# A change to a kernel

A Trainium2 kernel in raw Bass. Each change is traced through the code before it is run; then its result is given, and at the end why.

## The inputs

From the reference program:

~~~python
D_MODEL = 1024
BATCH = 1
SEQ = 256
DEPTH = 2
GRID_W = 64
CTX_LEN = 256
MIX_WIDTH = D_MODEL
A_WIDTH = MIX_WIDTH // 2
B_WIDTH = MIX_WIDTH - A_WIDTH
SHORT_CONV_W = 3
CONFORMER_CONV_W = 31
AB_IN = 3 * A_WIDTH + 2 * B_WIDTH
C_HEAD_DIM = 64
C_V_DIM = 2 * C_HEAD_DIM
C_HEADS = (MIX_WIDTH // 2) // C_V_DIM
C_QK = C_HEADS * 2 * C_HEAD_DIM
C_V = C_HEADS * C_V_DIM
HY_WIDTH = MIX_WIDTH - C_V
CD_IN = 2 * C_QK + C_V + 3 * HY_WIDTH
Q_BLOCK = 128
ROPE_THETA = 10000.0
HY_BANDS = 16
HY_EMB = 2 * HY_BANDS + 1
HY_ORDER = 64
HY_MIN_DECAY = math.log(1e-2) / 1.5
HY_MAX_DECAY = math.log(1e-2) / 0.3
N_EXPERTS = 16
EXPERT_FF = 1024
EC_CAPACITY = 2
NORM_EPS = 1e-6
SUBLN_EPS = 1e-5
NA_HEADS = 8
NA_HEAD_DIM = 64
NA_WIN_ROWS = 8
NA_WIN_COLS = 16
NA_QCOL_BLOCK = NA_WIN_COLS
NA_KCOL_BLOCK = 2 * NA_WIN_COLS
SW_HEADS = 8
SW_KV_HEADS = 2
SW_HEAD_DIM = 64
SW_WINDOW = 128
SW_BLOCK = 128
REL_BUCKETS = 32
REL_MAX_DIST = 128
D_FF = 2816
N_BRANCHES = 2
EPS = 1e-6
NEG = -1e30
def setup_inputs(seed=0):
    out = dict(first_inputs(seed))
    for name, value in second_inputs(seed + 1).items():
        if name != "x":
            out[name + "_2"] = value
    return out
def setup_inputs(seed=0):
    import zlib
    import numpy as np
    out = dict(_drawn_inputs(seed))
    spreads = {}
    factors = {'conv_b_bias': 7.278,
     'ln_b_g': 2.731,
     'ln_b_b': 8.0,
     'g_q': 4.969,
     'g_k': 5.701,
     'lam_q2': 8.0,
     'lam_k2': 6.277,
     'g_subln': 3.351,
     'hf_b1': 3.569,
     'hf_freq': 4.902,
     'hf_b2': 2.731,
     'mix_norm_2': 3.719,
     'b_gate_2': 8.0,
     'na_q_norm_2': 8.0,
     'na_k_norm_2': 8.0,
     'na_rpb_2': 4.141,
     'sw_q_norm_2': 8.0,
     'sw_k_norm_2': 8.0,
     'sw_sink_2': 8.0,
     't5_rel_table_2': 8.0}
    for name, (base, spread) in spreads.items():
        noise = np.random.default_rng([zlib.crc32(name.encode()), seed]).standard_normal(out[name].shape)
        drawn = base * np.exp(spread * noise) if base else spread * noise
        out[name] = jnp.asarray(drawn.astype(out[name].dtype))
    for name, factor in factors.items():
        out[name] = (out[name] * factor).astype(out[name].dtype)
    return out
~~~

## The kernel

This version passes the check below. Parts that the changes do not touch are left out, as marked.

~~~python
import math
import numpy as np
import concourse.bass as bass
from concourse import mybir
F32 = mybir.dt.float32
ACT = mybir.ActivationFunctionType
ALU = mybir.AluOpType
AX = mybir.AxisListType
P = 128
D = 1024
KB = D // P
T = 256
NS = 2
TT = T // P
# ... lines 15 to 21 left out
FB = FF // P
GRID = 64
ROWS = T // GRID
NA_H, SW_H, DH = 8, 8, 64
# ... lines 26 to 31 left out
SLOTS, SLOT = 14, 2048
# ... lines 33 to 36 left out
    at, out = 0, {}
# ... lines 38 to 100 left out
def middle_constants():
    f32 = np.float32
    inv = (f32(10000.0) ** (-np.arange(16, dtype=f32) / f32(16))).astype(f32)
# ... lines 104 to 129 left out
    def up(self, key=None, steps=1):
        self.n += steps * self.unit
        if key is not None:
            assert key not in self.table, key
            self.table[key] = self.n
        return self.sem, steps * self.unit
    def at(self, key):
        return self.sem, 1 if self.known is None else self.known[key]
# ... lines 138 to 142 left out
    def wait_ge(self, sem, value):
        if value > self.seen.get(sem.name, 0):
            self.seen[sem.name] = value
            self.eng.wait_ge(sem, value)
class Box:
    pass
def chunk_plan(a):
# ... lines 150 to 178 left out
    for n, (kind, j) in enumerate(AB_STEPS):
        if n >= FIRST_STEPS:
            step(kind, j)
        for l, pair, q in AB_QUARTERS[n] if n >= FIRST_STEPS else []:
# ... lines 183 to 194 left out
    def ada_section(l, sec):
        for q in range(KB // 2):
            add(("ada_section", l, sec, q), a["w_ada"][l, 2 * P * q:2 * P * (q + 1), D * sec:D * sec + D])
# ... lines 198 to 205 left out
    def ffn(l, n):
        gate, up, down = (a[f"ffn{n}_w_{x}_2"][l] for x in ("gate", "up", "down"))
        for c in range(FB // 2):
            add(("gate", l, n, c), gate[:, 256 * c:256 * c + 256])
            add(("up", l, n, c), up[:, 256 * c:256 * c + 256])
        for c in range(FB // 2):
# ... lines 212 to 218 stand in the diff
                add(("branch", l, n, c), w[l][:, 512 * c:512 * c + 512])
        for c in range(KB // 2):
# ... lines 221 to 226 left out
_QUARTERS = [(l, pair, q) for l, pair in ((0, 1), (0, 2), (1, 0)) for q in range(KB // 2)]
# ... lines 228 to 234 left out
FIRST_BANK, TURN_BANK = 6, 7
# ... lines 236 to 242 left out
MIX_GROUPS = (("qa", 0, 1), ("ka", 2, 3), ("qs", 6, 7), ("va", 4, 5))
GROUPS = {"ffn1": FB // 2, "ffn2": FB // 2, "mix": len(MIX_GROUPS)}
# ... lines 245 to 273 left out
        for c, (_, src, k) in enumerate(plan[i:i + n]):
            to[:, c] = src.reshape(k, P, -1).transpose(1, 0, 2).reshape(P, SLOT)
    return out.reshape(-1)
def memory(nc):
# ... lines 278 to 289 left out
        at = top[0]
# ... lines 291 to 300 left out
    M.ring = [hold(f"ring{s}", 2 * SLOT) for s in range(SLOTS // 2)]
    M.H, M.U = hold("hidden", NS, KB, T), hold("normed", NS, KB, T)
# ... lines 303 to 318 left out
    at = far.at
# ... lines 320 to 326 left out
    ab.rinv, ab.mean, ab.GI = c("ab_rinv", 512), c("ab_mean", 512), c("ab_gate_in", 512)
# ... lines 328 to 334 left out
    ab.sum = c("ab_ln_sum", 512)
    ab.first_sq = ab.Y.rearrange("p (s i) n -> p s i n", s=NS)
    ab.ones = ab.mean[:, 0:P]
# ... lines 338 to 341 left out
        S = NS - l
# ... lines 343 to 346 left out
        m.root, m.rinv = c(f"moe{l}_root", 8), c(f"moe{l}_rinv", 8)
# ... lines 348 to 355 left out
        at = -(-third.at // 8) * 8
# ... lines 357 to 370 left out
    chunk = lambda name, at: put(name, arena + 4 * at, SLOT)
# ... lines 372 to 382 left out
    cd.Q, cd.K, cd.V = c("cd_q", HEADS, T), c("cd_k", HEADS, NS * T), c("cd_v", NS * TT, HEADS * P)
    cd.PROD, cd.GO, cd.UT = c("cd_product", JB, T), c("cd_gate_out", JB, T), c("cd_product_t", TT, AW)
    cd.sq, cd.rinv = c("cd_squares", 2, 512), c("cd_rinv", 512)
# ... lines 386 to 388 left out
    cd.root, cd.tinv = c("cd_root", NS * TT), c("cd_token_rinv", NS * TT)
# ... lines 390 to 393 left out
    M.squares = {"moe0": ab.sq, "moe1": m.SG.rearrange("p (n t) -> p n t", n=2), "cd": cd.sq}
# ... lines 395 to 405 left out
    y.rinv = put("late_rinv", modulation, T)
    cut = lambda at, *shape: gates[:, at:at + math.prod(shape)].rearrange(
        f"p ({' '.join('abc'[:len(shape)])}) -> p {' '.join('abc'[:len(shape)])}", **dict(zip("abc", shape)))
    y.US, y.C1, y.C2, y.C22 = cut(0, 4, 4, P), cut(2048, 2, T), cut(2560, 2, T), gates[:, 3072:3072 + T]
    y.sg, y.first = cut(3328, 2, T), ctx_u[:, 1792:1792 + T]
    y.back = [gates[:, 2048 + 512 * i:2560 + 512 * i] for i in range(4)]
# ... lines 412 to 418 left out
    y.KS, y.KSX = heads[:, 12 * T:13 * T], heads[:, 13 * T:14 * T]
    y.VA = heads[:, 14 * T:18 * T].rearrange("p (t n) -> p t n", t=TT)
    y.VS = heads[:, 18 * T:19 * T].rearrange("p (t n) -> p t n", t=TT)
# ... lines 422 to 428 stand in the diff
    y.PT = [spare[:, 1024 + 512 * n:1536 + 512 * n].rearrange("p (k q) -> p k q", k=TT) for n in range(2)]
    y.t1 = [y.KA[:, 2 * n:2 * n + 2, :] for n in range(2)]
    y.g8, y.stats = [M.small[:, 2 * l:2 * l + 2] for l in range(LAYERS)], M.small[:, 16:16 + 16 * 8]
    y.rinv_t, y.rinv_8 = M.small[:, 144:144 + TT], M.small[:, 146:146 + TT]
    y.head_sums, y.head_roots = ([M.small[:, at + 16 * i:at + 16 * i + 16] for i in range(2)] for at in (160, 192))
# ... lines 434 to 438 left out
def turned_of(M, l, pair):
    return M.ada_turned[:, (3 * l + pair) % 2, :].rearrange("p (c j s) -> p c j s", c=4, j=4)
# ... lines 441 to 450 left out
        at = VEC[name][0] + i
# ... lines 452 to 454 left out
    at, n = KEPT[name]
# ... lines 456 to 458 left out
        at = LVEC[name][0] + i
# ... lines 460 to 464 left out
def part_of(y, t, r):
    return ((y.C1[:, 0, :], y.C2[:, 1, :]), (y.C2[:, 0, :], y.C22))[t][r]
# ... lines 467 to 475 left out
    S = Box()
    S.tensor = Signal(nc, "tensor_done", known)
    S.scalar = Signal(nc, "scalar_done", known)
    S.vector = Signal(nc, "vector_done", known)
    S.pool = Signal(nc, "pool_done", known)
    S.chunk = Signal(nc, "chunk_free", known)
    S.landed = [Signal(nc, f"landed{s}", known, 16) for s in range(SLOTS + 12)]
    S.into = {n: Signal(nc, f"in_{n}", known, 16) for n in
              ("vectors", "kept", "x", "ctx", "filter", "decay", "dft", "middle", "idft", "layers", "late", "sw_bias", "na_bias")}
    S.distance = Signal(nc, "out_distance", known, 16)
    S.sent = Signal(nc, "out_sent", known, 16)
    return S
class Ring:
    def __init__(self, plan, M, S):
        self.plan, self.S = plan, S
        self.index = {name: i for i, (name, _, _) in enumerate(plan)}
        self.first = {i + c: i for i, n in transfers(plan) for c in range(n)}
# ... lines 493 to 495 left out
        at = lambda *name: self.index[name] // 2
        come = self.come = [at("expert", 0, 0, 0, 0) + 1, at("expert", 1, 0, 0, 0) + 3]
        go = [at("expert", 0, NE // 2, 0, 0), at("gate", 0, 1, 0)]
        waiting, self.place, self.before = list(range(own)), {}, {}
# ... lines 500 to 512 left out
        at = i % 2
# ... lines 514 to 517 left out
        before = self.before[i // 2]
# ... lines 519 to 530 left out
    def free(self, name, n=1):
        assert self.S.chunk.n + n == self.index[name] + 1, (name, self.S.chunk.n, self.index[name])
        return self.S.chunk.up(name, n)
# ... lines 534 to 536 left out
def sync_program(nc, a, out, M, S, ring):
# ... lines 538 to 549 left out
    for i, n in transfers(ring.plan):
# ... lines 551 to 555 left out
        if ring.to_be_free(i, n):
            sp.wait_ge(S.chunk.sem, ring.to_be_free(i, n))
# ... lines 558 to 564 left out
        half, t = QUARTERS[p]
# ... lines 566 to 570 left out
KEYS_BANK = 6
def tensor_program(nc, M, S, ring):
    pe = Engine(nc.tensor)
    done, V, A, I = S.tensor, S.vector, S.scalar, S.into
    vec, bank = vec_of(M), M.banks
    ident, ones, halves, swap = (kept_of(M, n) for n in ("ident", "ones", "halves", "rope_swap"))
    U = M.U
    def mm(o, lhsT, rhs, start, stop):
        return nc.tensor.matmul(o, lhsT, rhs, start=start, stop=stop, skip_group_check=True)
# ... lines 580 to 598 left out
    def ada_part(l, pair, q, used=None):
# ... lines 600 to 627 left out
        _, (b, at), row, _ = section_of(M, sec)
# ... lines 629 to 737 left out
        def product(b, tile, half, ks=range(KB)):
# ... lines 739 to 774 left out
        for n, (kind, j) in enumerate(AB_STEPS):
# ... lines 776 to 807 left out
    def moe(l):
# ... lines 809 to 904 left out
        def back(g, n):
# ... lines 906 to 979 left out
    def mixer_cd():
# ... lines 981 to 1037 left out
        def values_in(s, t, between=None):
# ... lines 1039 to 1048 left out
            ins.then_inc(*(ring.free(names[1], 2) if (s, t) == (0, TT - 1) else done.up(("v", s, t))))
        def short_conv(c, n):
# ... lines 1051 to 1058 left out
            ins.then_inc(*ring.free(name))
# ... lines 1060 to 1081 left out
        def sub_sum(h):
            pe.wait_ge(*A.at(("sub_square", h)))
            mm(bank[5][:, T:2 * T], ones, cd.Y[:, h, :], True, True).then_inc(*done.up(("sub_sum", h)))
# ... lines 1085 to 1145 left out
    def distance_bias():
        y = M.late
        pe.wait_ge(*I["late"].at("all"))
        pe.wait_ge(*A.at(("ffn1", 0, "hidden", 1)))
        mm(bank[TURN_BANK][0:SW_H, :], y.table, y.hot, True, True).then_inc(*done.up("distance"))
    def layer(l, rest):
        y = M.late
        def wait_gained(name, half, tokens, k=3):
            for t in tokens if by_quarters(l, name) else ():
                pe.wait_ge(*V.at((name, l, "gained", half, t)))
            if not by_quarters(l, name):
                pe.wait_ge(*V.at((name, l, "gained", (4 * half + k) | 1)))
        def raw(half, t):
            return lambda k: U[:, 0, 4 * half + k, P * t:P * t + P]
# ... lines 1160 to 1163 left out
        def group(tag, c, squares, between=None, after_x=None, after_z=None, after_w=None):
            names = columns_of(l, tag, c)
            gate, up, tw = ring.tile(names[0]), ring.tile(names[1]), y.TW[c % 2]
            first, (x, z, w) = bank[first_bank(c)], (bank[b] for b in PRODUCTS[c % 2])
            def s(i):
                pe.wait_ge(*V.at((tag, l, "s", i)))
                return lambda k: y.US[:, i, k, :]
            def t(i):
# ... lines 1172 to 1178 stand in the diff
                pe.wait_ge(*A.at((tag, l, "first", c - 1)))
            product(first[:, 0:T], raw(0, 0), gate[:, 0:4]).then_inc(*done.up((tag, l, "first", c)))
            if c >= 2:
                pe.wait_ge(*V.at((tag, l, "x", c - 2)))
            product(x[:, T:2 * T], s(1), t(1))
            product(x[:, 0:T], raw(1, 0), gate[:, 4:8]).then_inc(*done.up((tag, l, "x", c)))
            if after_x:
# ... lines 1186 to 1192 stand in the diff
            if after_z:
                after_z(c - 1)
            if c >= 2:
                pe.wait_ge(*V.at((tag, l, "w", c - 2)))
            product(w[:, 0:T], raw(1, 1), t(3))
            pe.wait_ge(*ring.landed(names[1]))
            product(w[:, T:2 * T], s(3), up[:, 4:8]).then_inc(*ring.free(names[1], 2))
            if after_w:
                after_w(c - 1)
        def first_group(tag, names, gate, up, first, x, z, w, s, t, squares, between):
# ... lines 1203 to 1214 left out
            if by_quarters(l, tag):
                before, lb = stage_before(l, tag)
                pe.wait_ge(*V.at((before, lb, "back", 3)))
# ... lines 1218 to 1220 left out
            elif (l, tag) == (0, "ffn1"):
# ... lines 1222 to 1233 left out
            pe.wait_ge(*ring.landed(names[1]))
            product(w[:, T:2 * T], s(3), up[:, 4:8]).then_inc(*ring.free(names[1], 2))
# ... lines 1236 to 1243 stand in the diff
            def turned(c):
                pe.wait_ge(*V.at((tag, l, "hid", c)))
                pe.wait_ge(*(A.at((tag, l, "hidden", c - 1)) if c else A.at((tag, l, "root"))))
                if (l, n, c) == (0, 1, 2):
                    pe.wait_ge(*A.at("distance"))
                for j in range(2):
                    for t in range(TT):
                        ins = turn(bank[TURN_BANK][:, T * j + P * t:T * j + P * t + P], y.hid[:, t, P * j:P * j + P])
                ins.then_inc(*done.up((tag, l, "turned", c)))
            groups = GROUPS[tag]
            for c in range(groups):
                if (l, n, c) == (0, 1, 3):
                    distance_bias()
                group(tag, c, squares, between, after_x=turned)
# ... lines 1258 to 1277 left out
            def quarter_turned(i):
                pe.wait_ge(*V.at((tag, l, "back", i)))
# ... lines 1280 to 1285 left out
            for c in range(last):
# ... lines 1287 to 1295 left out
                ins.then_inc(*ring.free(("down", l, n, c)))
# ... lines 1297 to 1299 left out
            for what in DOWN:
# ... lines 1301 to 1304 left out
                if what == "S4 B22":
                    ins.then_inc(*ring.free(("down", l, n, groups - 1), 2))
# ... lines 1307 to 1313 left out
        rest = ffn(1, y.sq8_heads if l else y.sq8, rest)
        mixer_2(l, group, rest)
        return ffn(2, y.sq8_heads)
    def mixer_2(l, group, rest):
        y = M.late
        def heads_turned(r):
            def turn_heads(c):
                what = MIX_GROUPS[c][0]
                pe.wait_ge(*V.at(("head_normed", l, what, r)))
# ... lines 1323 to 1351 stand in the diff
            tile = ring.tile(name)
            b = VALUES_BANK[n % 2]
            pe.wait_ge(*ring.landed(name))
            pe.wait_ge(*(V.at(("gate", l, n - 2)) if n >= 2 else V.at(("mix", l, "w", GROUPS["mix"] - 1))))
            for k in range(KB):
                ins = mm(bank[b][:, 0:T], tile[:, k, P * half:P * half + P], U[:, 0, k, :], k == 0, k == KB - 1)
            ins.then_inc(*(ring.free(name) if half else done.up(("gate", l, n))))
        def heads_of(m):
            kind, blk = divmod(m, NA_H // 2)
            return kind, blk, [(h, DH * (h % 2)) for h in (2 * blk, 2 * blk + 1)]
        def scores(m):
            kind, blk, heads = heads_of(m)
            pe.wait_ge(*(V.at(("ks_swapped", l)) if kind else A.at(("head", l, "ka", 1))))
            pe.wait_ge(*V.at(("biased", l, m - 1, 1) if m else ("mix", l, "z", 2)))
            for t in range(TT):
                for b, (h, p0) in enumerate(heads):
                    q = (y.QS if kind else y.QA)[p0:p0 + DH, blk, P * t:P * t + P]
                    if kind:
                        k = (y.KS if (h // 4) == h % 2 else y.KSX)[p0:p0 + DH, :]
                    else:
                        k = y.KA[p0:p0 + DH, blk, :]
# ... lines 1373 to 1381 left out
                        ins = turn(bank[2 + i][:, T * k + P * t:T * k + P * t + P], y.SC[i][:, t, P * k:P * k + P])
                ins.then_inc(*done.up(("turned_2", l, m, i)))
# ... lines 1384 to 1393 stand in the diff
                for i, (h, p0) in enumerate(heads):
                    v = y.VS[:, k, DH * (h // 4):DH * (h // 4) + DH] if kind else y.VA[:, k, DH * h:DH * h + DH]
                    ins = mm(bank[6][p0:p0 + DH, 0:T], v, y.PT[i][:, k, :], k == 0, k == TT - 1)
            ins.then_inc(*done.up(("values_2", l, m)))
        def branch(p, n):
# ... lines 1399 to 1410 left out
            ins.then_inc(*(ring.free(name, 4) if last else done.up(("branch", l, p, n))))
        pairs = NA_H
        for m in range(pairs):
            if m:
                turned(m - 1)
            scores(m)
            gates(2 * m)
# ... lines 1418 to 1425 stand in the diff
        branch(1, 0)
        branch(0, 1)
# ... lines 1428 to 1431 left out
        for c in range(KB // 2):
# ... lines 1433 to 1441 left out
            ins.then_inc(*ring.free(name))
# ... lines 1443 to 1446 left out
    rest = None
    for l in range(LAYERS):
        rest = layer(l, rest)
    rest()
def scalar_program(nc, a, M, S, ring):
    act = Engine(nc.scalar)
    done, V, TE, I = S.scalar, S.vector, S.tensor, S.into
    vec, bank = vec_of(M), M.banks
    H, U = M.H, M.U
    MAIN, SUB = M.eps[:, 0:1], M.eps[:, 1:2]
    def load(name, dst, src, key=None):
        nc.scalar.dma_start(dst, src).then_inc(*I[name].up(key))
    def root(key, o, total, scale, eps):
        nc.scalar.activation(o, total, ACT.Sqrt, bias=eps, scale=scale).then_inc(*done.up(key))
# ... lines 1461 to 1466 left out
    def ada_row(l, pair):
        act.wait_ge(*S.chunk.at(("ada", l, pair, 1, KB // 2 - 1)))
        nc.scalar.copy(M.ada_row, bank[ADA_BANKS[l, pair][0]][:, :]).then_inc(*done.up(("ada_row", l, pair)))
    def ada_turned(l, pair):
        act.wait_ge(*TE.at(("ada_turn", l, pair)))
        if 3 * l + pair >= 2:
            act.wait_ge(*V.at(("ada",) + divmod(3 * l + pair - 2, 3)))
        nc.scalar.copy(turned_of(M, l, pair), bank[ADA_BANKS[l, pair][1]][:, :].rearrange("p (c j m) -> p c j m", c=4, j=4)[:, :, :, 0:NS]).then_inc(*done.up(("ada_turned", l, pair)))
    def section_row(sec):
        act.wait_ge(*S.chunk.at(("ada_section", 1, sec, KB // 2 - 1)))
        b, _, row, _ = section_of(M, sec)
# ... lines 1478 to 1480 left out
        _, (b, at), _, turned = section_of(M, sec)
# ... lines 1482 to 1492 left out
    def mixer_ab():
# ... lines 1494 to 1496 left out
        table = lambda n, function: nc.scalar.activation(ab.GI[:, n:n + 1], MAIN, function).then_inc(*done.up())
# ... lines 1498 to 1504 left out
        for i in range(JB):
            nc.scalar.activation(ab.first_sq[:, 0, i, :], flat(H[:, 0, 2 * i:2 * i + 2, :]), ACT.Square).then_inc(*done.up(("ab", "square", 0, i)))
        table(1, ACT.Sqrt)
        for s in range(NS):
            act.wait_ge(*TE.at(("ab", "sum", s)))
            root(("ab", "root", s), ab.rinv[:, s * T:s * T + T], bank[5 - s][:, 0:T], 1.0 / D, MAIN)
        turned = M.ada_turned[:, 0, :].rearrange("p (c j s) -> p c j s", c=KB // 2, j=4)
        for c in range(KB // 2):
            act.wait_ge(*(TE.at(("ada_column", c)) if c else S.chunk.at(("ada_columns", 1, 0))))
# ... lines 1514 to 1517 left out
            for k in (2 * c, 2 * c + 1):
                act.wait_ge(*V.at(("ab", "scaled", k, 1)))
                nc.scalar.activation(U[:, 1, k, :], U[:, 1, k, :], ACT.Identity, bias=M.MOD[:, 0, 0, k, 1:2],
                                     scale=M.FOLD[:, 0, 0, k, 1:2]).then_inc(*done.up(("ab", "normed", k)))
# ... lines 1522 to 1533 left out
        for n, (kind, j) in enumerate(AB_STEPS):
# ... lines 1535 to 1549 left out
        for j in range(JB):
# ... lines 1551 to 1553 left out
            nc.scalar.activation(ab.sq[:, j % 2, :] if j else ab.sum, ab.Z[:, j, :], ACT.Square).then_inc(*done.up(("ln_square", j)))
# ... lines 1555 to 1557 left out
        for j in range(JB):
            act.wait_ge(*V.at(("whitened", j)))
            nc.scalar.activation(ab.Y[:, JB + j, :], ab.Z[:, j, :], ACT.Silu, bias=vec("ln_b_b", j),
                                 scale=vec("ln_b_g", j)).then_inc(*done.up(("y_b", j)))
# ... lines 1562 to 1567 left out
        before = k - 3 if own else k - 2
# ... lines 1569 to 1643 left out
    def mixer_cd():
# ... lines 1645 to 1676 left out
        def short_conv(c, n):
            i = CONVS.index((c, n))
            act.wait_ge(*S.chunk.at(("in_cd", conv_chunk(c, n))))
# ... lines 1680 to 1691 left out
        def values(h):
            act.wait_ge(*TE.at(("values", h)))
            nc.scalar.activation(cd.Y[:, h, :], bank[5][:, 0:T], ACT.Square).then_inc(*done.up(("sub_square", h)))
# ... lines 1695 to 1728 left out
    def layer(l):
        y = M.late
        def squares(name, to, before):
            for p in range(KB // 2):
                act.wait_ge(*before(p))
                if by_quarters(l, name):
                    half, t = QUARTERS[p]
                    part = lambda x: x[:, 4 * half:4 * half + 4, P * t:P * t + P]
                    nc.scalar.activation(part(to), part(y.h0), ACT.Square).then_inc(*done.up((name, l, "square", p)))
                    continue
                nc.scalar.activation(to[:, 2 * p:2 * p + 2, :], y.h0[:, 2 * p:2 * p + 2, :], ACT.Square).then_inc(*done.up((name, l, "square", p)))
        def ffn(n):
            tag = f"ffn{n}"
            groups = FB // 2
            def turned(c):
                act.wait_ge(*TE.at((tag, l, "turned", c)))
                nc.scalar.copy(flat(y.HID[:, 2 * c:2 * c + 2, :]), bank[TURN_BANK][:, :]).then_inc(*done.up((tag, l, "hidden", c)))
            for c in range(groups):
# ... lines 1747 to 1750 left out
                if c == 0:
                    act.wait_ge(*TE.at((tag, l, "sum")))
                    root((tag, l, "root"), y.rinv_t, bank[TURN_BANK][:, 0:TT], 1.0 / D, MAIN)
                if (l, n, c) == (0, 1, 3):
                    act.wait_ge(*TE.at("distance"))
                    nc.scalar.copy(y.dist[0:SW_H, :], bank[TURN_BANK][0:SW_H, :]).then_inc(*done.up("distance"))
# ... lines 1757 to 1766 left out
                else:
                    act.wait_ge(*V.at((tag, l, "inverse")))
                for t, key in enumerate(("x", "w")):
                    act.wait_ge(*V.at((tag, l, key, c)))
                    nc.scalar.activation(y.sg[:, t, :], (y.C2 if t else y.C1)[:, 0, :], ACT.Silu,
                                         scale=y.rinv_t[:, t:t + 1]).then_inc(*done.up((tag, l, "silu", c, t)))
            turned(groups - 1)
            act.wait_ge(*TE.at((tag, l, "product", "A11 B11")))
            nc.scalar.copy(y.back[0], bank[DOWN["A11 B11"]][:, :]).then_inc(*done.up((tag, l, "back")))
# ... lines 1776 to 1778 left out
        gain = {"qa": y.g8[l][:, 0:1], "ka": layer_vec_of(M, l)("na_k_norm"), "qs": y.g8[l][:, 1:2], "ks": layer_vec_of(M, l)("sw_k_norm")}
        def head_squares(sums, to, x, first):
            for h in range(x.shape[1] // DH):
                part = slice(DH * h, DH * h + DH)
                ins = nc.scalar.activation(to[:, part], x[:, part], ACT.Square, accum_out=sums[:, first + h:first + h + 1])
                ins.then_inc(*done.up())
        def part_squares(c, t, r):
            head_squares(y.head_sums[c % 2], y.by_token[c % 2][:, t, T * r:T * r + T], part_of(y, t, r), 8 * t + 4 * r)
        def head_root(what, c, n):
            act.wait_ge(*done.now())
            for t in range(TT):
                part = slice(n * t, n * t + n)
                root(("head_root", l, what) if t else None, y.head_roots[c % 2][:, part], y.head_sums[c % 2][:, part], y.rinv_8[:, t:t + 1], MAIN)
        def head_out(what, r):
            to = heads_of_kind(M, what, r)
            got = bank[TURN_BANK][:, :]
            if what in ("qa", "qs"):
                to, got = reversed_queries(flat(to)), got.rearrange("p (n q) -> p n q", q=P)
            else:
# ... lines 1798 to 1846 stand in the diff
            nc.scalar.activation(y.GATES[:, n, :], y.GATES[:, n, :], ACT.Sigmoid, bias=lvec("b_gate", n)).then_inc(*done.up(("gate", l, n)))
        def softmax(m):
            kind, blk = divmod(m, NA_H // 2)
# ... lines 1850 to 1869 left out
        for m in range(NA_H):
            if m:
                turned(m - 1)
            softmax(m)
            gates(2 * m)
# ... lines 1875 to 1882 stand in the diff
        ffn(2)
    def load_late():
        y = M.late
        act.wait_ge(*S.chunk.at(("expert", 1, NE - 1, 2, KB // 2 - 1)))
# ... lines 1887 to 1896 left out
def vector_program(nc, M, S, ring):
    dve = Engine(nc.vector)
    done, A, TE, I = S.vector, S.scalar, S.tensor, S.into
    v = nc.vector
    vec, bank = vec_of(M), M.banks
    H, U = M.H, M.U
    def scaled(tag, l, n, streams, rinv):
        for k in range(KB):
            for i, s in enumerate(streams):
                v.scalar_tensor_tensor(out=U[:, s, k, :], in0=H[:, s, k, :], scalar=M.FOLD[:, l, n, k, s:s + 1],
                                       in1=rinv[:, i * T:i * T + T], op0=ALU.mult, op1=ALU.mult).then_inc(*done.up((tag, "scaled", k, s)))
    def invert(key, x, name=None):
        dve.wait_ge(*A.at(key))
        v.reciprocal(x, x).then_inc(*done.up(name))
        dve.wait_ge(*done.now())
    def ada(l, pair):
        turned = turned_of(M, l, pair)
        dve.wait_ge(*A.at(("ada_turned", l, pair)))
        for j in range(4):
# ... lines 1916 to 1918 left out
            ins.then_inc(*done.up(("ada", l, pair) if j == 3 else None))
# ... lines 1920 to 1957 left out
    def back(tag, kind, l, streams):
        for n in range(KB):
            c, half = divmod(n, 2)
            dve.wait_ge(*(S.chunk.at((kind, c)) if half else TE.at((tag, "back", n))))
            for i, s in enumerate(streams):
                ins = v.scalar_tensor_tensor(out=H[:, s, n, :], in0=bank[BACK_BANKS[tag][n % 4]][:, i * T:i * T + T], scalar=M.MOD[:, l, 2, n, s:s + 1],
                                             in1=H[:, s, n, :], op0=ALU.mult, op1=ALU.add)
                ins.then_inc(*done.up((tag, "back", n) if s == streams[-1] else None))
# ... lines 1966 to 1968 left out
    def mixer_ab():
# ... lines 1970 to 1975 left out
        v.memset(ab.ones, 1.0).then_inc(*done.up("ones"))
# ... lines 1977 to 1980 left out
        def whitened(k, s):
            v.tensor_tensor(U[:, s, k, :], H[:, s, k, :], ab.rinv[:, s * T:s * T + T], ALU.mult).then_inc(*done.up(("ab", "scaled", k, s)))
# ... lines 1983 to 1988 left out
        for c in range(KB // 2):
            ks = slice(2 * c, 2 * c + 2)
# ... lines 1991 to 2006 left out
        def glu(j):
            dve.wait_ge(*S.chunk.at(("in_ab", "glu", j)))
# ... lines 2009 to 2011 left out
        def conv_b(j, first=0, end=TAPS_B):
# ... lines 2013 to 2032 left out
        for n, (kind, j) in enumerate(AB_STEPS):
# ... lines 2034 to 2080 left out
    def moe(l):
# ... lines 2082 to 2088 left out
        rinv = m.rinv[:, 0:TT * S_]
# ... lines 2090 to 2095 left out
        by_token = m.tmp.rearrange("p (t s) e -> p t (s e)", t=TT)
# ... lines 2097 to 2109 left out
        for _ in range(CAP // 8):
# ... lines 2111 to 2207 left out
    def mixer_cd():
# ... lines 2209 to 2220 left out
        inverse = cd.tinv.rearrange("p (t s o) -> p s t o", s=NS, o=1).broadcast_to([P, NS, TT, P])
# ... lines 2222 to 2347 left out
    def gained(l, name, ks):
# ... lines 2349 to 2351 left out
        at = LVEC[name + "_norm"][0]
        gain = M.lvec[:, l, at + ks[0]:at + ks[-1] + 1].rearrange("p (k o) -> p k o", o=1).broadcast_to([P, len(ks), T])
        v.tensor_tensor(U[:, 0, ks[0]:ks[-1] + 1, :], M.late.h0[:, ks[0]:ks[-1] + 1, :], gain, ALU.mult).then_inc(*done.up((name, l, "gained", ks[-1])))
    def quarter_gained(l, name, half, t):
        at = LVEC[name + "_norm"][0] + 4 * half
        gain = M.lvec[:, l, at:at + 4].rearrange("p (k o) -> p k o", o=1).broadcast_to([P, 4, P])
        part = lambda x: x[:, 4 * half:4 * half + 4, P * t:P * t + P]
        dve.wait_ge(*done.now())
        v.tensor_tensor(part(U[:, 0]), part(M.late.h0), gain, ALU.mult).then_inc(*done.up((name, l, "gained", half, t)))
# ... lines 2361 to 2367 left out
    def layer(l):
# ... lines 2369 to 2377 left out
                v.tensor_tensor(sq[:, 0, :], sq[:, 0, :], sq[:, 1, :], ALU.add).then_inc(*done.up((name, l, "squares")))
# ... lines 2379 to 2385 left out
            v.tensor_tensor(sq[:, 0, :], sq[:, 0, :], sq[:, 1, :], ALU.add).then_inc(*done.up((name, l, "squares")))
        def weights_summed(tag, c, which=range(4)):
            names = columns_of(l, tag, c)
            gate, up, tw = ring.tile(names[0]), ring.tile(names[1]), y.TW[c % 2]
            for name in names:
                dve.wait_ge(*ring.landed(name))
            if c >= 2:
                dve.wait_ge(*S.chunk.at(columns_of(l, tag, c - 2)[1]))
            terms = ((up[:, 0:4], gate[:, 0:4]), (up[:, 4:8], tw[:, 0]), (up[:, 4:8], up[:, 0:4]), (gate[:, 4:8], tw[:, 1]))
            for i in which:
                a, b = terms[i]
                if i in (1, 3):
                    dve.wait_ge(*done.at((tag, l, "t", c, i // 2)))
                v.tensor_tensor(tw[:, i], a, b, ALU.subtract).then_inc(*done.up((tag, l, "t", c, i)))
        def pair(b):
# ... lines 2401 to 2422 left out
        def ffn(n):
# ... lines 2424 to 2433 left out
            if (l, n) == (0, 1):
                dve.wait_ge(*S.chunk.at(ring.last_freed(WEIGHT_SUMS[0])))
# ... lines 2436 to 2450 left out
            def down_weights(c):
# ... lines 2452 to 2454 left out
                dve.wait_ge(*S.chunk.at(("up", l, n, groups - 2 if c < 2 else groups - 1) if before is None else ("down", l, n, before)))
# ... lines 2456 to 2461 left out
            def down_blocks(lot):
                c0, c1 = 4 * lot, min(4 * lot + 4, groups)
                dve.wait_ge(*A.at((tag, l, "hidden", c1 - 1)))
                if lot == 1:
                    dve.wait_ge(*S.chunk.at(("up", l, n, groups - 1)))
                if lot == 2:
                    dve.wait_ge(*S.chunk.at(("down", l, n, 3)))
# ... lines 2469 to 2498 left out
            def product_of(what):
                dve.wait_ge(*(S.chunk.at(("down", l, n, groups - 1)) if what == "S4 B22" else TE.at((tag, l, "product", what))))
# ... lines 2501 to 2515 left out
            dve.wait_ge(*A.at((tag, l, "back")))
# ... lines 2517 to 2535 left out
        v.tensor_scalar(y.g8[l][:, 0:1], lvec("na_q_norm"), DH ** -0.5, None, ALU.mult).then_inc(*done.up())
        v.tensor_scalar(y.g8[l][:, 1:2], lvec("sw_q_norm"), DH ** -0.5, None, ALU.mult).then_inc(*done.up())
        dve.wait_ge(*done.now())
        ffn(1)
        def heads_scaled(c):
            what = MIX_GROUPS[c][0]
            inv = y.head_roots[c % 2].rearrange("p (t r h o) -> p t r h o", t=TT, r=2, o=1)
            if c >= 2:
                dve.wait_ge(*TE.at(("head_turned", l, MIX_GROUPS[c - 2][0], 1)))
            invert(("head_root", l, what), y.head_roots[c % 2])
            for rr in range(2):
                for t in range(TT):
                    by_head = lambda x: x.rearrange("p (h f) -> p h f", f=DH)
                    v.scalar_tensor_tensor(out=by_head(y.by_token[c % 2][:, t, T * rr:T * rr + T]), in0=by_head(part_of(y, t, rr)),
                                           scalar=y.rinv_t[:, t:t + 1], in1=inv[:, t, rr].broadcast_to([P, 4, DH]), op0=ALU.mult,
# ... lines 2551 to 2590 stand in the diff
            dve.wait_ge(*TE.at(("scores_2", l, m)))
            dve.wait_ge(*(I["sw_bias"].at(TT - 1) if kind else S.pool.at(("na_bias", l, TT - 1))))
            for i in range(2):
# ... lines 2594 to 2614 left out
                    v.tensor_scalar(y.SC[i][:, t, :], y.SC[i][:, t, :], total[:, t:t + 1], None, ALU.mult).then_inc(*done.up(("probs_2", l, m, i) if t else None))
        def gates(n):
            c, half = divmod(n, 2)
# ... lines 2618 to 2630 stand in the diff
        for p in range(KB // 2):
            for n in range(2):
                b = 2 * (p % 2) + n
                dve.wait_ge(*(S.chunk.at(("branch", l, "sw", 1)) if (p, n) == (KB // 2 - 1, 1) else TE.at(("branch", l, p, n))))
# ... lines 2635 to 2639 left out
        for c in range(KB // 2):
            dve.wait_ge(*S.chunk.at(("out_2", l, c)))
            both_blocks = flat(h0[:, 2 * c:2 * c + 2, :])
            v.tensor_tensor(both_blocks, both_blocks, bank[c % 4][:, :], ALU.add).then_inc(*done.up(("hidden", l, "mix", c)))
            gained(l, "ffn2", (2 * c, 2 * c + 1))
# ... lines 2645 to 2651 left out
def pool_program(nc, a, M, S, ring):
    pool = Engine(nc.gpsimd)
    done, V, A, TE, I = S.pool, S.vector, S.scalar, S.tensor, S.into
    y = M.late
    def squares_added(tag, n=KB - 1):
        to = M.squares_sum[tag]
        for k in range(1, n):
# ... lines 2659 to 2662 left out
            nc.gpsimd.tensor_tensor(to, to, x, ALU.add).then_inc(*done.up((tag, "squares", k)))
    def weights_summed(l, tag):
        names = columns_of(l, tag, 0)
        gate, up, tw = ring.tile(names[0]), ring.tile(names[1]), y.TW[0]
        if tag == "ffn2":
            pool.wait_ge(*S.chunk.at(columns_of(l, "mix", 2)[1]))
        else:
            before, lb = stage_before(l, tag)
            pool.wait_ge(*S.chunk.at(("down", lb, int(before[3]), max(c for c, x in enumerate(DOWN_PLACE) if x < 2))))
        for name in names:
            pool.wait_ge(*ring.landed(name))
        terms = ((up[:, 0:4], gate[:, 0:4]), (up[:, 4:8], tw[:, 0]), (up[:, 4:8], up[:, 0:4]), (gate[:, 4:8], tw[:, 1]))
        for i in (0, 1, 3, 2) if by_quarters(l, tag) else (2, 0, 1, 3):
            if i in (1, 3):
                pool.wait_ge(*done.at((tag, l, "t", i // 2)))
            nc.gpsimd.tensor_tensor(tw[:, i], *terms[i], ALU.subtract).then_inc(*done.up((tag, l, "t", i)))
    ab = M.ab
    for j in range(1, JB):
# ... lines 2681 to 2683 left out
        nc.gpsimd.tensor_tensor(ab.sum, ab.sum if j > 1 else ab.Z[:, 0, :], ab.Z[:, j, :], ALU.add).then_inc(*done.up(("ln_total", j)))
    for j in range(1, JB):
# ... lines 2686 to 2688 left out
        nc.gpsimd.tensor_tensor(ab.sum, ab.sum, ab.sq[:, j % 2, :], ALU.add).then_inc(*done.up(("ln_squares", j)))
# ... lines 2690 to 2692 left out
    for l in range(LAYERS):
# ... lines 2694 to 2697 left out
        pool.wait_ge(*S.chunk.at(("down", l, 1, MASKS_AFTER)))
# ... lines 2699 to 2706 left out
    M, S = memory(nc), signals(nc, known)
    ring = Ring(plan, M, S)
# ... lines 2709 to 2728 left out
def kernel(**inputs):
# ... lines 2730 to 2738 left out
    _, known = build({})
    nc, _ = build(known)
    r = run_bass_kernel_spmd(nc, [{f"in_{n}": v for n, v in arrays.items()}], core_ids=[0])
    return np.ascontiguousarray(r.results[0]["out"].T)[None]
~~~

## The check

Each version is built for the chip and then run in the instruction-level simulator with its race detector on. The run must end, and the outputs must be finite and agree with the reference within bounds. A version can fail by a data race, a semaphore race, a deadlock, NaN or inf, wrong values, a read of memory that it has not written, or a refusal by the build. The simulator fills memory that was never written with NaN and refuses most reads of bytes that still belong to an earlier tile.

## Change 1, to the kernel above

~~~diff
--- before.py
+++ after.py
@@ -212,7 +212,7 @@
             add(("down", l, n, c), down[256 * c:256 * c + 256, :])
     for l in range(LAYERS):
         ffn(l, 1)
-        for c in (*(c for _, *pair in MIX_GROUPS for c in pair), *range(8, 17)):
+        for c in (8, *(c for _, *pair in MIX_GROUPS for c in pair), *range(9, 17)):
             add(("in_2", l, c), a["w_in_2"][l][:, 256 * c:256 * c + 256])
         for n, w in (("na", a["w_branch_na_2"]), ("sw", a["w_branch_sw_2"])):
             for c in range(2):
@@ -422,7 +422,7 @@
     y.OUT2, y.merged, y.h0 = M.U[:, 1], M.H[:, 1], M.H[:, 0]
     spare = M.H[:, 1].rearrange("p k t -> p (k t)")
     y.by_token = [spare[:, 1024 * i:1024 * i + 1024].rearrange("p (t f) -> p t f", t=TT) for i in range(2)]
-    y.keys_by_token = y.C1[:, :, 0:P]
+    y.keys_by_token = y.by_token[1][:, :, 0:P]
     y.sq8, y.sq8_heads = M.H[:, 1], heads[:, 0:KB * T].rearrange("p (n t) -> p n t", t=T)
     y.hid = spare[:, 0:512].rearrange("p (t n) -> p t n", t=TT)
     y.SC = [spare[:, 512 * n:512 * n + 512].rearrange("p (t k) -> p t k", t=TT) for n in range(2)]
@@ -1172,7 +1172,7 @@
                 pe.wait_ge(*(V.at((tag, l, "t", c, i)) if c or (l, tag) == (0, "ffn1") else S.pool.at((tag, l, "t", i))))
                 return tw[:, i]
             pe.wait_ge(*ring.landed(names[0]))
-            if c == 0:
+            if c == 0 and tag != "mix":
                 first_group(tag, names, gate, up, first, x, z, w, s, t, squares, between)
                 return
             if c > 1:
@@ -1186,7 +1186,7 @@
                 after_x(c - 1)
             if c >= 2:
                 pe.wait_ge(*V.at((tag, l, "z", c - 2)))
-            else:
+            elif c:
                 pe.wait_ge(*A.at((tag, l, "first", 0)))
             product(z[:, T:2 * T], s(0), t(0))
             product(z[:, 0:T], s(2), t(2)).then_inc(*done.up((tag, l, "z", c)))
@@ -1236,8 +1236,6 @@
             pe.wait_ge(*V.at((tag, l, "squares")))
             for tt in range(TT):
                 ins = mm(bank[TURN_BANK][:, tt:tt + 1], squares[:, 0, P * tt:P * tt + P], ones[:, 0:1], True, True)
-            if tag == "mix":
-                ins = mm(bank[TURN_BANK][:, T:2 * T], ones, squares[:, 0, :], True, True)
             ins.then_inc(*done.up((tag, l, "sum")))
         def ffn(n, squares, between=None):
             tag = f"ffn{n}"
@@ -1323,29 +1321,40 @@
                 if r:
                     pe.wait_ge(*A.at(("head", l, what, 0)))
                 else:
-                    pe.wait_ge(*A.at(("head", l, MIX_GROUPS[c - 1][0], 1) if c else ("mix", l, "root")))
+                    pe.wait_ge(*A.at(("head", l, MIX_GROUPS[c - 1][0], 1) if c else ("head", l, "ks")))
                 for j in range(2):
                     for t in range(TT):
                         f = T * r + P * j
                         ins = turn(bank[TURN_BANK][:, T * j + P * t:T * j + P * t + P], y.by_token[c % 2][:, t, f:f + P])
                 ins.then_inc(*done.up(("head_turned", l, what, r)))
             return turn_heads
-        def keys_turned():
+        def keys_turned(_):
             pe.wait_ge(*V.at(("head_normed", l, "ks")))
-            pe.wait_ge(*A.at(("head", l, "qs", 1)))
+            pe.wait_ge(*A.at(("mix", l, "root")))
             for t in range(TT):
                 ins = turn(bank[TURN_BANK][:, P * t:P * t + P], y.keys_by_token[:, t, :])
             ins.then_inc(*done.up(("head_turned", l, "ks")))
-        for c in range(GROUPS["mix"]):
-            group("mix", c, y.sq8_heads, rest, after_z=heads_turned(0), after_w=heads_turned(1))
         name = ("in_2", l, 8)
         tile = ring.tile(name)
         pe.wait_ge(*ring.landed(name))
-        pe.wait_ge(*A.at(("mix", l, "first", GROUPS["mix"] - 1)))
+        for i, (t, half) in enumerate(((0, 0), (1, 1), (1, 0), (0, 1))):
+            if i == 0:
+                pe.wait_ge(*V.at(("ffn1", l, "back", 1)))
+            if i == 2:
+                rest()
+            pe.wait_ge(*V.at(("mix", l, "gained", half, t)))
+            for k in range(4 * half, 4 * half + 4):
+                ins = mm(bank[KEYS_BANK][:, T * t:T * t + T], U[:, 0, k, P * t:P * t + P], tile[:, k, :], (i, k) == (0, 0), i >= 2 and k % 4 == 3)
+        ins.then_inc(*ring.free(name))
+        pe.wait_ge(*V.at(("mix", l, "squares")))
+        squares = y.sq8_heads
         for t in range(TT):
-            for k in range(KB):
-                ins = mm(bank[KEYS_BANK][:, T * t:T * t + T], U[:, 0, k, P * t:P * t + P], tile[:, k, :], k == 0, k == KB - 1)
-        ins.then_inc(*ring.free(name))
+            mm(bank[TURN_BANK][:, t:t + 1], squares[:, 0, P * t:P * t + P], ones[:, 0:1], True, True)
+        mm(bank[TURN_BANK][:, T:2 * T], ones, squares[:, 0, :], True, True).then_inc(*done.up(("mix", l, "sum")))
+        for c in range(GROUPS["mix"]):
+            if c == 1:
+                pe.wait_ge(*V.at(("head_normed", l, "ks")))
+            group("mix", c, None, after_z=heads_turned(0) if c else keys_turned, after_w=heads_turned(1) if c else None)
         def gates(n):
             c, half = divmod(n, 2)
             name = ("in_2", l, 9 + c)
@@ -1384,10 +1393,6 @@
         def values(m):
             kind, blk, heads = heads_of(m)
             pe.wait_ge(*A.at(("out_2", l, m - 1) if m else ("va", l)))
-            if m == 0:
-                pe.wait_ge(*V.at(("head_normed", l, "ks")))
-            if kind:
-                pe.wait_ge(*V.at(("vs", l)))
             for i in range(2):
                 pe.wait_ge(*A.at(("turned_2", l, m, i)))
             for k in range(TT):
@@ -1418,8 +1423,6 @@
             if m:
                 values(m - 1)
             gates(2 * m + 1)
-            if m == 1:
-                keys_turned()
         turned(pairs - 1)
         branch(0, 0)
         values(pairs - 1)
@@ -1798,49 +1801,42 @@
                 to = flat(to)
             act.wait_ge(*TE.at(("head_turned", l, what, r)))
             nc.scalar.activation(to, got, ACT.Identity, scale=gain[what]).then_inc(*done.up(("head", l, what, r)))
+        act.wait_ge(*TE.at(("mix", l, "sum")))
+        root(("mix", l, "root_t"), y.rinv_t, bank[TURN_BANK][:, 0:TT], 1.0 / D, MAIN)
+        root(("mix", l, "root"), y.rinv, bank[TURN_BANK][:, T:2 * T], 1.0 / D, MAIN)
+        for t in range(TT):
+            head_squares(y.head_sums[1], y.keys_by_token[:, t, :], bank[KEYS_BANK][:, T * t:T * t + P], 2 * t)
+        act.wait_ge(*V.at(("mix", l, "inverse")))
+        nc.scalar.activation(y.rinv_8, y.rinv_t, ACT.Square, scale=DH ** -0.5).then_inc(*done.up())
+        head_root("ks", 1, 2)
         for c, (what, *_) in enumerate(MIX_GROUPS):
             act.wait_ge(*TE.at(("mix", l, "first", c)))
             if c:
                 act.wait_ge(*V.at(("mix", l, "x", c - 1)))
             nc.scalar.copy(y.first, bank[first_bank(c)][:, 0:T]).then_inc(*done.up(("mix", l, "first", c)))
-            if c == 0:
-                act.wait_ge(*V.at(("mix", l, "x", 0)))
-                part_squares(0, 0, 0)
-                act.wait_ge(*TE.at(("mix", l, "sum")))
-                root(("mix", l, "root_t"), y.rinv_t, bank[TURN_BANK][:, 0:TT], 1.0 / D, MAIN)
-                root(("mix", l, "root"), y.rinv, bank[TURN_BANK][:, T:2 * T], 1.0 / D, MAIN)
             act.wait_ge(*V.at(("mix", l, "x", c)))
-            if what == "va":
+            if what != "va":
+                part_squares(c, 0, 0)
+            if c:
                 head_out(MIX_GROUPS[c - 1][0], 0)
-                head_out(MIX_GROUPS[c - 1][0], 1)
-                act.wait_ge(*V.at(("mix", l, "w", c)))
-                for t in range(TT):
-                    for rr in range(2):
-                        nc.scalar.activation(y.VA[:, t, T * rr:T * rr + T], part_of(y, t, rr), ACT.Identity,
-                                             scale=y.rinv_t[:, t:t + 1]).then_inc(*done.up(("va", l) if (t, rr) == (1, 1) else None))
-                continue
-            if c:
-                part_squares(c, 0, 0)
-                head_out(MIX_GROUPS[c - 1][0], 0)
-            act.wait_ge(*V.at(("mix", l, "z", c)))
-            part_squares(c, 1, 1)
+            else:
+                act.wait_ge(*TE.at(("head_turned", l, "ks")))
+                nc.scalar.activation(y.KS, bank[TURN_BANK][:, 0:T], ACT.Identity, scale=gain["ks"]).then_inc(*done.up(("head", l, "ks")))
+            if what != "va":
+                act.wait_ge(*V.at(("mix", l, "z", c)))
+                part_squares(c, 1, 1)
             if c:
                 head_out(MIX_GROUPS[c - 1][0], 1)
             act.wait_ge(*V.at(("mix", l, "w", c)))
-            part_squares(c, 0, 1)
-            part_squares(c, 1, 0)
-            if c == 0:
-                act.wait_ge(*V.at(("mix", l, "inverse")))
-                nc.scalar.activation(y.rinv_8, y.rinv_t, ACT.Square, scale=DH ** -0.5).then_inc(*done.up())
-            head_root(what, c, 8)
-        act.wait_ge(*S.chunk.at(("in_2", l, 8)))
-        act.wait_ge(*done.at(("va", l)))
-        for t in range(TT):
-            head_squares(y.head_sums[1], y.keys_by_token[:, t, :], bank[KEYS_BANK][:, T * t:T * t + P], 2 * t)
-        head_root("ks", 1, 2)
-        def keys_out():
-            act.wait_ge(*TE.at(("head_turned", l, "ks")))
-            nc.scalar.activation(y.KS, bank[TURN_BANK][:, 0:T], ACT.Identity, scale=gain["ks"]).then_inc(*done.up(("head", l, "ks")))
+            if what != "va":
+                part_squares(c, 0, 1)
+                part_squares(c, 1, 0)
+                head_root(what, c, 8)
+                continue
+            for t in range(TT):
+                for rr in range(2):
+                    nc.scalar.activation(y.VA[:, t, T * rr:T * rr + T], part_of(y, t, rr), ACT.Identity,
+                                         scale=y.rinv_t[:, t:t + 1]).then_inc(*done.up(("va", l) if (t, rr) == (1, 1) else None))
         lvec = layer_vec_of(M, l)
         def gates(n):
             act.wait_ge(*V.at(("gate", l, n)))
@@ -1875,8 +1871,6 @@
             if m:
                 values(m - 1)
             gates(2 * m + 1)
-            if m == 1:
-                keys_out()
         turned(NA_H - 1)
         values(NA_H - 1)
         squares("ffn2", y.sq8_heads, lambda p: V.at(("hidden", l, "mix", p)))
@@ -2551,40 +2545,37 @@
                                            op1=ALU.mult).then_inc(*done.up(("head_normed", l, what, rr) if t else None))
         blocks_summed(l, "mix", 3)
         squares_added("mix", y.sq8_heads)
+        weights_summed("mix", 1, (0, 1))
+        invert(("mix", l, "root_t"), y.rinv_t, ("mix", l, "inverse"))
+        inv = y.head_roots[1][:, 0:4].rearrange("p (t h o) -> p t h o", t=TT, o=1)
+        invert(("head_root", l, "ks"), y.head_roots[1][:, 0:4])
+        for t in range(TT):
+            v.tensor_scalar(y.VS[:, t, :], bank[KEYS_BANK][:, T * t + P:T * t + T], y.rinv_t[:, t:t + 1], None,
+                            ALU.mult).then_inc(*done.up())
+        for t in range(TT):
+            by_head = lambda x: x.rearrange("p (h f) -> p h f", f=DH)
+            v.scalar_tensor_tensor(out=by_head(y.keys_by_token[:, t, :]), in0=by_head(bank[KEYS_BANK][:, T * t:T * t + P]),
+                                   scalar=y.rinv_t[:, t:t + 1], in1=inv[:, t].broadcast_to([P, 2, DH]), op0=ALU.mult,
+                                   op1=ALU.mult).then_inc(*done.up(("head_normed", l, "ks") if t else None))
         first_sums("mix", 0)
-        weights_summed("mix", 1, (0, 1))
         more_sums("mix", 0)
-        invert(("mix", l, "root_t"), y.rinv_t, ("mix", l, "inverse"))
+        weights_summed("mix", 1, (2, 3))
         last_sums("mix", 0)
-        weights_summed("mix", 1, (2, 3))
         for c in range(1, GROUPS["mix"]):
-            heads_scaled(c - 1)
             more = c < GROUPS["mix"] - 1
             if more:
                 weights_summed("mix", c + 1, (0, 1))
             else:
                 invert(("mix", l, "root"), y.rinv)
+            heads_scaled(c - 1)
             first_sums("mix", c)
             more_sums("mix", c)
             if more:
                 weights_summed("mix", c + 1, (2, 3))
             last_sums("mix", c)
-        def keys_scaled():
-            inv = y.head_roots[1][:, 0:4].rearrange("p (t h o) -> p t h o", t=TT, o=1)
-            for t in range(TT):
-                v.tensor_scalar(y.VS[:, t, :], bank[KEYS_BANK][:, T * t + P:T * t + T], y.rinv_t[:, t:t + 1], None,
-                                ALU.mult).then_inc(*done.up(("vs", l) if t else None))
-            dve.wait_ge(*A.at(("va", l)))
-            invert(("head_root", l, "ks"), y.head_roots[1][:, 0:4])
-            for t in range(TT):
-                by_head = lambda x: x.rearrange("p (h f) -> p h f", f=DH)
-                v.scalar_tensor_tensor(out=by_head(y.keys_by_token[:, t, :]), in0=by_head(bank[KEYS_BANK][:, T * t:T * t + P]),
-                                       scalar=y.rinv_t[:, t:t + 1], in1=inv[:, t].broadcast_to([P, 2, DH]), op0=ALU.mult,
-                                       op1=ALU.mult).then_inc(*done.up(("head_normed", l, "ks") if t else None))
-        def keys_swapped():
-            dve.wait_ge(*A.at(("head", l, "ks")))
-            v.tensor_copy(y.KSX[0:DH, :], y.KS[DH:P, :]).then_inc(*done.up())
-            v.tensor_copy(y.KSX[DH:P, :], y.KS[0:DH, :]).then_inc(*done.up(("ks_swapped", l)))
+        dve.wait_ge(*A.at(("head", l, "ks")))
+        v.tensor_copy(y.KSX[0:DH, :], y.KS[DH:P, :]).then_inc(*done.up())
+        v.tensor_copy(y.KSX[DH:P, :], y.KS[0:DH, :]).then_inc(*done.up(("ks_swapped", l)))
         def softmax(m):
             kind, blk = divmod(m, NA_H // 2)
             st = y.stats[:, 64 * (m % 2):64 * (m % 2) + 64]
@@ -2618,13 +2609,8 @@
             dve.wait_ge(*(S.chunk.at(("in_2", l, 9 + c)) if half else TE.at(("gate", l, n))))
             v.tensor_tensor(y.GATES[:, n, :], bank[VALUES_BANK[n % 2]][:, 0:T], y.rinv, ALU.mult).then_inc(*done.up(("gate", l, n)))
         dve.wait_ge(*done.now())
-        dve.wait_ge(*S.chunk.at(("in_2", l, 8)))
         for m in range(NA_H):
             softmax(m)
-            if m == 0:
-                keys_scaled()
-            if m == 2:
-                keys_swapped()
             gates(2 * m)
             gates(2 * m + 1)
         dve.wait_ge(*A.at(("gate", l, 2 * KB - 1)))
~~~

### Trace

1. Diff by hunks.
- Plan: `in_2` chunk 8 moves ahead of chunks 0-7; the total is unchanged.
- Memory: `keys_by_token` moves from `C1` to `by_token[1][:, :, 0:P]` (H stream 1).
- `group`: the mix no longer takes `first_group` at c=0, and the z wait becomes `elif c`.
- The sum helper loses its mix branch.
- PE: the keys product (bank 6) and the sums (bank 7) go before the groups; `keys_turned` is hooked after z of group 0; waits on `vs`, `head_normed ks`, `qs` and `first 3` go.
- ACT: roots, key squares and the `ks` root come first; `KS` is copied at c=0; the va path is merged.
- DVE: VS and the normed keys come before group 0's sums, KSX after the groups; `weights_summed` and `heads_scaled` are reordered; the wait on `va` goes.

2. Chunk order. `Ring.free` asserts strict order. PE frees chunk 8 (n=1), then `ring.free(names[1], 2)` for (0,1), (2,3), (6,7), (4,5), then 9 onward. The plan is 8,0,1,2,3,6,7,4,5,9..16. Equal, so the assert holds. The groups now straddle slot pairs, but each tile is looked up by its own name and each landing is waited for by name. DVE asks for group c+1 while group c is held: four chunks against 10 slots.

3. Keys accumulation. The (t, half) order is (0,0),(1,1),(1,0),(0,1). Only (i,k)=(0,0) has start. By the Trainium skill's PSUM page, start clears the bits of the whole 2 KiB bank. Trip 0 writes columns 0:256 with k 0-3. Trip 1 writes 256:512 with k 4-7: the bits are clear, so it overwrites. Trip 2 adds k 0-3 to t=1 with stop at k=3, and trip 3 adds k 4-7 to t=0 with stop at k=7. Each half gets all eight k. The values are right, provided that `rest()` at i=2 does not start a group in bank 6; its target bank is in left-out lines.

4. Can the keys hang on the quarters? Trips 0 and 1 need `gained` (half 0,t 0) and (1,1) before `rest()`. `QUARTERS` and the split between `ffn` and `rest` are left out. The printed lines neither show a cycle nor rule one out. Nor do they show which reader of bank 6 `("ffn1", l, "back", 1)` covers.

5. Does group 0 overwrite banks that the down products still occupy? Before group 0 PE waits for all four `gained` keys and `("mix", l, "squares")`, which DVE emits after the back work. The removed `back 3` wait of `first_group` lies behind that on the DVE count.

6. Bank 6 against `first`. Group 1 writes its `first` with no wait on `first 0`, so `first_bank(1)` has to differ from `first_bank(0)`; groups above 1 wait for `first c-1`. At c=1 PE now waits `V head_normed ks`. That increment follows the DVE reads of bank 6 for VS and the keys. The ACT squares of the bank precede `head_root ks`, which `invert` awaited. ACT and DVE reads are apart in time too. z of group 1 still waits `A first 0`; group 0's own z needs no such wait, since `first 0` cannot have been copied from a bank it writes in the same group without a loss in the old `group` layout. Closed.

7. Bank 7. The sum columns and the ones product are read by the two roots. `keys_turned` waits `A mix root`, the later one. `heads_turned(0)` of qa waits `A head ks`, after ACT's copy. The chain is sum, roots, ks turn, KS copy, qa turn.

8. The new home of the keys. `keys_by_token` is spare columns 1024:1152 and 1536:1664. ACT writes squares there, then DVE writes the normed keys after `head_root ks`, then PE turns them. The next writer is `part_squares(1,...)`; ACT waited `TE head_turned ks` during c=0. The mix squares are in `sq8_heads`, columns 0:8T of heads, so they do not overlap. `y.hid` is 0:512. `head_sums[1]` and `head_roots[1]` are rewritten at c=1, after V counts beyond `head_normed ks`.

9. Statistics. `root_t` writes rinv_t; DVE inverts it and `invert` waits `done.now()`; ACT squares it into rinv_8 after `V inverse`; `head_root` starts with `act.wait_ge(*done.now())`. With n=2 the sums are columns 2t:2t+2, and the view `[:, 0:4]` as (t h) agrees. `rinv` is written early and inverted at c=3, before the gates read it.

10. Deadlock by hand. DVE: `weights_summed 1` (landings only), root_t, ks root, VS, keys, sums 0. ACT: sum, roots, squares, `V inverse`, ks root, then `first 0`. PE: sum, `first 0`, x, z, `keys_turned` (V keys, A root), w. Trip c=1: DVE waits for the free of group 0, reached with no later DVE product; then `heads_scaled(0)`, needed by PE's turn in group 1 after z. `weights_summed 3` at c=2 waits for group 1's free; PE reaches it after `head_normed qa 0`, already given at c=1. At c=3, `mix root` is long done and `heads_scaled(2)` awaits ACT's trip 2. No cycle.

11. Removed waits.
- `vs`: PE's wait on `head_normed ks` is later on DVE than the VS writes.
- `A head qs 1`: scores(4) follows values(0), which waits `A va`, after `head_out(qs,1)` on ACT.
- `A first 3` before bank 6 is reused by values(0): `A va` is later again.
- Its side effect V w 2 before scores(0): heads_turned in group 3 waits `head_normed qs`, which DVE issues after last_sums(2).
- DVE's `A va`: it guarded C1 against the old key buffer. `GATES` block 8 starts at column 2048, which is C1; gates(8) comes at m=4 after scores(4), behind values(0) and so behind `A va`.

12. Early VS, KS and KSX. They occupy heads columns 18T, 12T and 13T, disjoint from the squares and from QA, QS, KA and VA as printed. DVE's read of KS follows `A head ks`. Both swaps complete before `ks_swapped`, which scores of kind 1 awaits. The copies read and write SBUF with one input, which is legal.

13. Forecast. No fault follows from the printed lines. The riskiest new access is the keys accumulation in bank 6 spread around `rest()`: its later reuse is closed by the c=1 wait on `head_normed ks`, while its first write rests on the unseen quarter lines. A bank race or a hang there is the residual risk; a pass is likelier.

Verdict before the run: it passes the check (chance of passing: 72 in 100).

### Result

The version passed the check. It also gave the right result on a Trainium2 chip.

## Why change 1 passed

A near version failed with a data race:

~~~text
PsumBankConflict: PSUM bank conflict (core 0): DVE READ(bank6) and the earlier Activation READ(bank6) both use PSUM bank 6, partitions 0-31, and nothing orders them: the earlier instruction is Activation instruction #442 and engine DVE is only synchronized with Activation instructions through #437.
Prior Instruction I-9825 : ACT Activation out=[dt.float32@hidden_56_set+3648:[[4096, 128], [1, 64]], dt.float32@small_64_set+179:[[256, 128], [1, 1]]] in=[dt.float32@bank6_set+320:[[512, 128], [1, 64]], 0, 1, 0] func=ActivationFunctionType.Square  update:S[scalar_done]++1
[cut]
~~~

From that version to this one:

~~~diff
--- before.py
+++ after.py
@@ -2548,9 +2548,9 @@
         weights_summed("mix", 1, (0, 1))
         invert(("mix", l, "root_t"), y.rinv_t, ("mix", l, "inverse"))
+        inv = y.head_roots[1][:, 0:4].rearrange("p (t h o) -> p t h o", t=TT, o=1)
+        invert(("head_root", l, "ks"), y.head_roots[1][:, 0:4])
         for t in range(TT):
             v.tensor_scalar(y.VS[:, t, :], bank[KEYS_BANK][:, T * t + P:T * t + T], y.rinv_t[:, t:t + 1], None,
                             ALU.mult).then_inc(*done.up())
-        inv = y.head_roots[1][:, 0:4].rearrange("p (t h o) -> p t h o", t=TT, o=1)
-        invert(("head_root", l, "ks"), y.head_roots[1][:, 0:4])
         for t in range(TT):
             by_head = lambda x: x.rearrange("p (h f) -> p h f", f=DH)
~~~

The delicate place is bank 6 (`KEYS_BANK`), which ACT and DVE both read before group 0's sums. ACT takes four squares from it with `head_squares(y.head_sums[1], y.keys_by_token[:, t, :], ...)`, and DVE takes `y.VS` and the normed keys. What keeps the reads apart is `invert(("head_root", l, "ks"), y.head_roots[1][:, 0:4])` standing before the `y.VS` loop. It begins with `dve.wait_ge(*A.at(key))`, and ACT calls `head_root("ks", 1, 2)` after the squares; that function starts with `act.wait_ge(*done.now())`.

The near version had that `invert` after the `y.VS` loop, so DVE had waited only for `root_t`. Its message names the ACT square with output `small_64_set+179` and input `bank6_set+320`. Column 179 is 176 + 3, and 320 is 256 + 64, so it is the fourth square (t = 1, second head). DVE was synchronized through #437, likely `root_t`; the second root and four squares then end at #442. The DVE reader is likely the `y.VS` `tensor_scalar`.

The deciding rule is in the message and in the Trainium skill's PSUM page: a ScalarE read and a VectorE read of one bank and quadrant collide, even without a write. This version ran correctly on the chip; the near version's behaviour on the chip is not shown.

The trace in hindsight. The forecast was right. Step 6 decided it: the ACT squares precede `head_root ks`, "which `invert` awaited", although step 13 ranked another bank 6 access as the riskiest.

Step 10 is false in "`weights_summed 1` (landings only)": for i = 1 it also waits `done.at((tag, l, "t", c, 0))`, DVE's own count, which closes no cycle.

Steps 3, 4 and 5 rested on left-out lines for `rest()`, the quarters and the back work. Step 6 inferred `first_bank` and the banks of z without their definitions, and step 11 took the base of `GATES` as given. Step 12 says "as printed" of QA, QS and KA, but their definitions are left out; only that of `y.VA` is printed. Step 2's "now straddle slot pairs" is unsupported too: it depends on the parity of chunk indices that the printed lines do not give. The pass in the simulator and on the chip settles the doubts about a hang and wrong values for this version; the simulator's race detector found no conflict in bank 6.

To carry over. When a change moves a PSUM read earlier, list every other engine that reads the same bank and quadrant, and check that waits order its reads against the moved ones, whichever side comes first; two unordered reads with no write between them still collide.
